# A change to a kernel

A Trainium2 kernel in raw Bass. Each change is traced through the code before it is run; then its result is given, and at the end why.

## The inputs

From the reference program:

~~~python
D_MODEL = 2048
BATCH = 1
SEQ = 256
DEPTH = 2
HEAD_DIM = 128
N_SB_HEADS = D_MODEL // (2 * HEAD_DIM)
N_FOX_HEADS = D_MODEL // (2 * HEAD_DIM)
SB_WIDTH = N_SB_HEADS * HEAD_DIM
FOX_WIDTH = N_FOX_HEADS * HEAD_DIM
IN_WIDTH = 3 * SB_WIDTH + 3 * FOX_WIDTH + N_FOX_HEADS
N_MLA_HEADS = 16
Q_LORA_RANK = 512
KV_LORA_RANK = 512
QK_NOPE_DIM = 128
QK_ROPE_DIM = 64
QK_HEAD_DIM = QK_NOPE_DIM + QK_ROPE_DIM
V_HEAD_DIM = 128
DOWN_WIDTH = Q_LORA_RANK + KV_LORA_RANK + QK_ROPE_DIM
D_FF = 4 * D_MODEL
BLOCK_Q = 128
ROPE_THETA = 10000.0
EPS = 1e-6
FORGET_BIAS_CENTER = 3.0
N_EVEN = (DEPTH + 1) // 2
N_ODD = DEPTH // 2
kernel_name = "hybrid_stickbreak_fox_mla_sqrelu"
_drawn_inputs = setup_inputs
def setup_inputs(seed: int = 0) -> dict:
    key = jax.random.key(seed)
    ks = jax.random.split(key, 24)
    def dense(k, shape, fan_in):
        return jax.random.normal(k, shape, jnp.float32) * (fan_in ** -0.5)
    def gain(k, shape):
        return 1.0 + 0.02 * jax.random.normal(k, shape, jnp.float32)
    x = jax.random.normal(ks[0], (BATCH, SEQ, D_MODEL), jnp.float32)
    offsets = jax.random.randint(ks[1], (BATCH, 1), 0, 2048, dtype=jnp.int32)
    positions = offsets + jnp.arange(SEQ, dtype=jnp.int32)[None, :]
    return {
        "x": x,
        "positions": positions,
        "ln_mix_g": gain(ks[2], (DEPTH, D_MODEL)),
        "ln_mlp_g": gain(ks[3], (DEPTH, D_MODEL)),
        "sf_w_in": dense(ks[4], (N_EVEN, D_MODEL, IN_WIDTH), D_MODEL),
        "sf_b_f": FORGET_BIAS_CENTER + 0.1 * jax.random.normal(ks[5], (N_EVEN, N_FOX_HEADS), jnp.float32),
        "fox_q_g": gain(ks[6], (N_EVEN, HEAD_DIM)),
        "fox_k_g": gain(ks[7], (N_EVEN, HEAD_DIM)),
        "sf_w_o": dense(ks[8], (N_EVEN, SB_WIDTH + FOX_WIDTH, D_MODEL), SB_WIDTH + FOX_WIDTH),
        "mla_w_down": dense(ks[9], (N_ODD, D_MODEL, DOWN_WIDTH), D_MODEL),
        "mla_q_a_g": gain(ks[10], (N_ODD, Q_LORA_RANK)),
        "mla_kv_a_g": gain(ks[11], (N_ODD, KV_LORA_RANK)),
        "mla_w_uq": dense(ks[12], (N_ODD, Q_LORA_RANK, N_MLA_HEADS * QK_HEAD_DIM), Q_LORA_RANK),
        "mla_w_ukv": dense(ks[13], (N_ODD, KV_LORA_RANK, N_MLA_HEADS * (QK_NOPE_DIM + V_HEAD_DIM)), KV_LORA_RANK),
        "mla_q_g": gain(ks[14], (N_ODD, QK_HEAD_DIM)),
        "mla_k_g": gain(ks[15], (N_ODD, QK_HEAD_DIM)),
        "mla_w_o": dense(ks[16], (N_ODD, N_MLA_HEADS * V_HEAD_DIM, D_MODEL), N_MLA_HEADS * V_HEAD_DIM),
        "mlp_w_up": dense(ks[17], (DEPTH, D_MODEL, D_FF), D_MODEL),
        "mlp_w_down": dense(ks[18], (DEPTH, D_FF, D_MODEL), D_FF),
    }
def setup_inputs(seed=0):
    import zlib
    import numpy as np
    out = dict(_drawn_inputs(seed))
    spreads = {}
    factors = {'ln_mix_g': 3.981,
     'sf_b_f': 40.848,
     'fox_q_g': 8.0,
     'fox_k_g': 8.0,
     'mla_q_a_g': 8.0,
     'mla_kv_a_g': 8.0,
     'mla_q_g': 8.0,
     'mla_k_g': 8.0}
    for name, (base, spread) in spreads.items():
        noise = np.random.default_rng([zlib.crc32(name.encode()), seed]).standard_normal(out[name].shape)
        drawn = base * np.exp(spread * noise) if base else spread * noise
        out[name] = __import__('jax').numpy.asarray(drawn.astype(out[name].dtype))
    for name, factor in factors.items():
        out[name] = (out[name] * factor).astype(out[name].dtype)
    return out
~~~

## The kernel

This version passes the check below. Parts that the changes do not touch are left out, as marked.

~~~python
from contextlib import ExitStack
import math
import numpy as np
import concourse.bass as bass
from concourse import mybir
F32 = mybir.dt.float32
F32R = mybir.dt.float32r
I32 = mybir.dt.int32
ALU = mybir.AluOpType
ACT = mybir.ActivationFunctionType
AX_X = mybir.AxisListType.X
P = 128
T = 256
TT = T // P
D = 2048
KT = D // P
HD = 128
NHG = 8
D_FF = 8192
NB = D_FF // D
RANK = 512
NOPE, ROPE = 128, 64
HALF = ROPE // 2
# ... lines 24 to 29 left out
N = 512
AHEAD = 4
# ... lines 32 to 51 stand in the diff
    for c in range(4):
        second.append((f"o{c}", "cols", full("mla_w_o", c * N)))
    return first, second
MIX0, MIX1 = plan_chunks()
FAST_QUADS = 0, 1, 3, 4, 6, 7
PLAIN_QUADS = 2, 5
# ... lines 58 to 74 left out
    first = block_load(layer, b0) + 20 + 2 * l
    return (first, first + 1) if first % SLOTS != SLOTS - 1 else (first + 1, first)
def block_plan(layer, b0):
    load = block_load(layer, b0)
# ... lines 79 to 95 left out
    def put(n, kind, load, half, count=0):
        out[n] = (kind, load, half, kind in ("raw", "b22") and load not in seen, count)
        if kind in ("raw", "b22"):
# ... lines 99 to 109 left out
PIECES = all_pieces()
# ... lines 111 to 114 left out
        for _, kts, _, _, width in loads:
# ... lines 116 to 119 left out
def shape_of(n):
    return SHAPES.get(n, (2, N))
# ... lines 122 to 125 left out
        n += 2 * len(loads)
    return out
# ... lines 128 to 133 stand in the diff
LAST_TURNS = tuple(quad_at(8) + j for j in (3, 5, 7))
LAST_TURN_BANK = 0, 4, 6
GAIN_COL = (0, 32, 16, 48)
# ... lines 137 to 139 left out
def rows_bank(no):
    return 2 * ((no if no < len(ROWS0) else no - len(ROWS0)) % 2)
# ... lines 142 to 145 left out
def plan_steps():
    plan = {}
# ... lines 148 to 162 stand in the diff
    for e in range(4):
        at(min(o + e + 3, o + 5), ("out", 12 + e))
# ... lines 165 to 175 left out
    at(AT0["q2"] + 3, ("cum", 0))
    at(13, ("sines", 0))
# ... lines 178 to 185 stand in the diff
    for g in range(8):
        b = [AT1[f"ukv{g + i}"] if g + i < 8 else AT1["o0"] for i in range(2)]
# ... lines 188 to 207 left out
    for at_, chunks in ((AT0, MIX0), (AT1, MIX1)):
        for name, kind, loads in chunks:
            if name == "q0":
# ... lines 211 to 219 stand in the diff
    plan[AT1["o0"] - 1].sort(key=lambda step: ("turn", "rows", "probs", "squares", "split").index(step[0]))
    for n in [*range(P_MIX0, P_MLP0), *range(P_MIX1, P_MLP1)]:
# ... lines 222 to 229 left out
def steps_after(n):
    return STEPS.get(n, [])
# ... lines 232 to 238 stand in the diff
            return ctx.enter_context(nc.sbuf_tensor(name, shape, dt))
        def sem(name):
            return ctx.enter_context(nc.semaphore(name))
# ... lines 242 to 244 left out
        raw = sb("raw", [P, SLOTS, 4 * N])
        halves = sb("halves", [P, SLOTS, 2, 2 * N], F32R)
        with nc.sbuf_tensor("sd_nat", [P, 4, 2, P], F32R) as sd_nat:
            pass
        nat = sb("nat", [P, 2, TT, N])
        with nc.sbuf_tensor("mix_r", [P, 8192], F32R) as mix_r:
            pass
        mix = sb("mix", [P, 8192])
# ... lines 253 to 258 left out
        ident = sb("ident", [P, P])
# ... lines 260 to 271 left out
        fl = sb("fl", [P, 3, TT, NHG])
# ... lines 273 to 276 left out
        rope_c = sb("rope_c", [P, 2, TT, ROPE])
        rope_s = sb("rope_s", [P, 2, TT, ROPE])
        kpe_ss = sb("kpe_ss", [P, TT])
        st = sb("st", [P, 4, 8])
# ... lines 281 to 283 left out
        r_tok = sb("r_tok", [P, TT])
# ... lines 285 to 290 left out
        v_tok = mix[:, 4096:6144].rearrange("p (b s n) -> p b s n", b=2, s=TT)
# ... lines 292 to 294 left out
        kv_tok = mix[:, 3072:6144].rearrange("p (b s h w n) -> p b s h w n", b=3, s=TT, h=2, w=2)
        q_tok = mix[:, 6144:6912].rearrange("p (s h n) -> p s h n", s=TT, h=2)
        k_tok = mix[:, 6912:7424].rearrange("p (s h n) -> p s h n", s=TT, h=2)
# ... lines 298 to 304 stand in the diff
        cum_i, cum_j = mix_r[:, 7168:7424], mix[:, 7424:7680]
        log_f4 = mix[:, 7680:7936].rearrange("p (s b n) -> p s b n", s=TT, b=4)
        pick = mix[:, 7936:7944]
        kpe = side[:, 0].rearrange("p (s n) -> p s n", s=TT)
        kpe_r = side[:, 1].rearrange("p (s n) -> p s n", s=TT)
        kpe_t = side[:, 2].rearrange("p (s n) -> p s n", s=TT)
# ... lines 311 to 328 left out
        psum = ctx.enter_context(nc.psum_tensor("psum", [P, 8, N], F32))
        SCORES, PROBS, OUT, TURN = psum[:, 4], psum[:, 5], psum[:, 6], psum[:, 7]
# ... lines 331 to 333 left out
        raw_loaded = [sem(f"raw_loaded{i}") for i in range(SLOTS)]
        x_loaded = [sem(f"x_loaded{s}") for s in range(FIRST)]
        first_turned, first_hi, first_split = sem("first_turned"), sem("first_hi"), sem("first_split")
        first_loaded = [sem(f"first_loaded{i}") for i in range(HALVED)]
# ... lines 338 to 343 stand in the diff
        right_read = sem("right_read")
        consts = sem("consts")
# ... lines 346 to 349 left out
        split_done = sem("split_done")
        x_added = sem("x_added")
# ... lines 352 to 358 stand in the diff
        turned, turn_read = sem("turned"), sem("turn_read")
        c_turned, c_hi, c_ready = sem("c_turned"), sem("c_hi"), sem("c_ready")
# ... lines 361 to 374 left out
        joint_copied, combined = sem("joint_copied"), sem("combined")
        half_summed, x_half, out_stored = sem("half_summed"), sem("x_half"), sem("out_stored")
# ... lines 377 to 384 stand in the diff
            kind, load, half, _, _ = PIECES[n]
            if kind == "b22":
                return raw[:, load % SLOTS, half * size + N:(half + 1) * size]
# ... lines 388 to 403 stand in the diff
                     (mla_kv_a_g.rearrange("a (k p) -> (a k) p", p=P), 38, 4),
                     (fox_q_g, 32, 1), (fox_k_g, 33, 1), (mla_q_g[:, 0:NOPE], 42, 1), (mla_k_g[:, 0:NOPE], 43, 1)]
        @block.sync
        def _(sp_):
            def free_slot(load, extra=0):
                if load >= SLOTS:
                    sp_.wait_ge(lo_done, LAST_OF[load - SLOTS] + 1 + extra)
                    if not isinstance(extra, int):
                        sp_.nop()
            def straight(chunks, load):
                for _, _, loads in chunks:
                    for matrix, kts, row, col, width in loads:
                        free_slot(load)
                        dst = raw[:, load % SLOTS, 0:kts * width].rearrange("p (k n) -> p k n", k=kts)
                        src = matrices[matrix][row:row + kts * P, col:col + width].rearrange("(k p) n -> p k n", p=P)
                        if load < HALVED:
                            sp_.dma_start(dst[:, 0:2], src[:, 0:2]).then_inc(first_loaded[load], 16)
# ... lines 421 to 426 stand in the diff
                        if load == HALVED:
                            load_x(FIRST - 1)
                        if load == 4:
                            for src, first, count in gain_rows:
                                sp_.dma_start(gain_in[1][first:first + count], src).then_inc(gains_loaded, 16)
                            sp_.dma_start(pos_i[:], positions[0].rearrange("(s p) -> p s", p=P),
                                          allow_slow_non_contiguous=True).then_inc(pos_loaded, 16)
                            for dst, src in ((rope_g[:, 0, :], mla_q_g[0, NOPE:QKD]),
                                             (rope_g[:, 1, :], mla_k_g[0, NOPE:QKD]), (b_f[:], sf_b_f[0])):
                                sp_.dma_start(dst, src.partition_broadcast(P)).then_inc(vecs_loaded, 16)
            def mlp_block(layer, b0):
                w_up, w_down = mlp_w_up[layer], mlp_w_down[layer]
                load0 = block_load(layer, b0)
                def fetch(load, src):
                    free_slot(load)
                    sp_.dma_start(raw[:, load % SLOTS].rearrange("p (k n) -> p k n", k=4),
                                  src.rearrange("(k p) n -> p k n", p=P)).then_inc(raw_loaded[load % SLOTS], 16)
# ... lines 444 to 480 left out
        def _(pool):
            made = [0]
            def own(ins):
                made[0] += 1
                ins.then_inc(const_step, 1)
                pool.wait_ge(const_step, made[0])
# ... lines 487 to 554 left out
            for g in range(8):
                pool.wait_ge(rows_read, ROWS1[f"uq{g}"] + 1)
# ... lines 557 to 581 left out
        def _(act):
            own_steps = [0]
            def own(ins):
                own_steps[0] += 1
                ins.then_inc(act_step, 1)
                act.wait_ge(act_step, own_steps[0])
            def split_hi(n):
                kind, load, half, first, count = PIECES[n]
                if load < HALVED and kind == "raw":
# ... lines 591 to 596 stand in the diff
                    act.wait_ge(pieces_used, n - SLOTS + 1)
                nc.scalar.copy(half_piece(n, 0), raw_piece(n)).then_inc(hi_done, 1)
            powers = [0]
            def power(m):
# ... lines 601 to 603 left out
                nc.scalar.activation(st[:, 2, 0:m], st[:, 3, 0:m], ACT.Exp, scale=-0.5).then_inc(rows_ln, 1)
            act.dma_start(gain_in[0], ln_mix_g.rearrange("l (k p) -> (l k) p", p=P)).then_inc(gain0_loaded, 16)
            act.preload_act_table_set("natural_log_exp_and_others")
            def square_x(tt):
# ... lines 608 to 644 left out
            def evict(dst, src, scale=None):
                if scale is None:
                    return nc.scalar.copy(dst, src)
                return nc.scalar.activation(dst, src, ACT.Copy, scale=scale)
            def square_rows(pairs):
                for src, junk, total, scale in pairs:
# ... lines 651 to 678 stand in the diff
            def late_squares(no):
                act.wait_ge(rows_read, no + 1)
                square_rows([(q_tok[:, tt, e], sq_tok[:, 2 * tt + e], st[:, 0, 2 * tt + e:1 + 2 * tt + e], None)
                             for tt in range(TT) for e in range(2)])
                power(8)
            def wide_rows(name, last_piece, no):
# ... lines 685 to 693 stand in the diff
                elif name[:2] == "uq":
                    if int(name[2]):
                        act.wait_ge(turned, 16 + 3 * int(name[2]))
                    if name != "uq7":
                        square_rows([(banks[tt][:, e * QKD:(e + 1) * QKD], sq_tok[:, 2 * tt + e],
                                      st[:, 0, 2 * tt + e:1 + 2 * tt + e], None) for tt in range(TT) for e in range(2)])
                elif name in ("q2", "k2", "q3", "k3"):
                    square_rows([(banks[tt][:, e * HD:(e + 1) * HD], mix[:, 6144 + (4 * tt + e) * HD:6144 + (4 * tt + e + 1) * HD],
                                  st[:, 0, 4 * tt + e:4 * tt + e + 1], r_tok[:, tt:tt + 1]) for tt in range(TT) for e in range(4)])
                for tt in range(TT):
# ... lines 704 to 715 stand in the diff
                        ins = evict(q_tok[:, tt].rearrange("p h n -> p (h n)"), banks[tt][:, 0:2 * QKD])
                return ins
            def cum():
                act.wait_ge(cum_done, 1)
                nc.scalar.copy(cum_i, TURN[:, 0:T]).then_inc(cum_hi, 1)
            def turn(t):
                if t < 16:
                    act.wait_ge(turned, t + 1)
                    g, what, half = t // 4, (t % 4) // 2, t % 2
                    dst = (qT, kT)[what][:, g % 2, 2 * half:2 * half + 2]
                    scale = ((SB_SCALE, None), (q_gain[:, 0:1], gains[:, 65:66]))[g // 2][what]
                    evict(dst, TURN.rearrange("p (h t) -> p h t", h=2), scale).then_inc(turn_read, 1)
            def turn_c(n):
                act.wait_ge(c_turned, n + 1)
                for i in range(2):
                    k = 2 * n + i
                    col = (70 if n < 2 else 66) + k % 4
# ... lines 733 to 735 left out
            def scores(n):
# ... lines 737 to 742 left out
                else:
                    act.wait_ge(max_ready, n - NHG + 1)
# ... lines 745 to 748 left out
            def probs(n):
# ... lines 750 to 753 left out
                else:
                    act.wait_ge(probs_turned, n + 1)
                    nc.scalar.copy(w_t(b), PROBS[:, 0:3 * P]).then_inc(probs_t, 1)
            def head_out(n):
                act.wait_ge(out_done, n + 1)
                if not out_on_pool(n):
                    nc.scalar.copy(a[:, n % KT, 0], head_bank(n)[:, 0:T]).then_inc(out_hi, 1)
                else:
                    if n >= 18:
                        act.wait_ge(out_ready, n - 1)
                    nc.scalar.copy(o_buf[:, n % 2], head_bank(n)[:, 0:T]).then_inc(out_copied, 1)
            def right_half(set_, end):
                act.wait_ge(pieces_used, end)
                nc.scalar.copy(s_buf, psum[:, 4 * set_:4 * set_ + 4, T:2 * T]).then_inc(right_read, 1)
            def mixer(chunks, start, rows_no, norm):
                n = start
                for name, kind, loads in chunks:
                    for j in range(2 * len(loads)):
                        for what, arg in steps_after(n):
# ... lines 773 to 776 left out
                            elif what == "turn_x":
                                if arg == 3:
                                    turned_x(norm - 1, 3, DOWN_BANK[3])
                                else:
                                    turned_x(norm, arg, out_bank(arg))
                            elif what == "rows":
# ... lines 783 to 790 stand in the diff
                                square_x(arg)
                            elif what == "first_x":
                                first_x(arg)
# ... lines 794 to 807 left out
            def token_sums_hi(no, i):
                act.wait_ge(a_step, 24 * no + 4 * i + 4)
                nc.scalar.copy(sd_of(i)[:, :, 0], a_sum).then_inc(sd_hi, 1)
            def mlp_block(layer, b0):
                base, no = block_base(layer, b0), block_no(layer, b0)
                for c in range(4):
# ... lines 814 to 822 left out
                    nc.scalar.copy(a[:, 4 * c:4 * c + 4, 0, :], y_buf).then_inc(y_hi, 1)
# ... lines 824 to 844 left out
        def _(dve):
            own_steps = [0]
            def own(ins):
                own_steps[0] += 1
                ins.then_inc(dve_step, 1)
                dve.wait_ge(dve_step, own_steps[0])
# ... lines 851 to 930 left out
            def first_r():
# ... lines 932 to 934 left out
                v.tensor_tensor(r_tok[:], st[:, 3, 0:TT], st[:, 2, 0:TT], ALU.mult).then_inc(r_ready, 1)
            def cum():
# ... lines 937 to 940 left out
                v.tensor_tensor(cum_i[rows_of[1]], TURN[rows_of[1], 0:T], cum_i[rows_of[1]].bitcast(F32), ALU.subtract)
                v.tensor_scalar(cum_j[rows_of[2]], cum_i[rows_of[2]].bitcast(F32), -1.0, None, ALU.mult)
                own(v.tensor_tensor(cum_j[rows_of[3]], cum_i[rows_of[3]].bitcast(F32), TURN[rows_of[3], 0:T], ALU.subtract))
# ... lines 944 to 950 stand in the diff
                    dve.wait_ge(logf_in, 1)
                    dve.wait_ge(logf_ln, 1)
# ... lines 953 to 958 left out
                elif name in ("q2", "k2", "q3", "k3"):
                    w = nat[:, "qk".index(name[0])].rearrange("p s (h n) -> p (s h) n", n=HD)
                    dve.wait_ge(squared, 1 + ("q2", "k2", "q3", "k3").index(name))
                    power(8, 1.0 / HD)
                    dve.wait_ge(rows_read, no + 1)
                    own(v.tensor_tensor(st[:, 3], st[:, 3], st[:, 2], ALU.mult))
                    v.tensor_tensor(w, w, st[:, 3].unsqueeze(2).broadcast_to([P, 8, HD]), ALU.mult)\
# ... lines 966 to 974 stand in the diff
                    v.tensor_tensor(w, w, st[:, 3, 0:TT].unsqueeze(2).broadcast_to([P, TT, N]), ALU.mult)\
# ... lines 976 to 993 stand in the diff
                    power(8, 1.0 / QKD)
                    v.tensor_tensor(st[:, 3], st[:, 3], st[:, 2], ALU.mult).then_inc(rk_ready, 1)
                    dve.wait_ge(rk_ready, g + 1)
                    dve.wait_ge(rows_read, no + 1)
# ... lines 998 to 1003 left out
            def norm_rows():
# ... lines 1005 to 1007 left out
                v.tensor_tensor(r_tok[:], st[:, 3, 0:TT], st[:, 2, 0:TT], ALU.mult).then_inc(r_ready, 1)
            def turn(t):
                dve.wait_ge(turned, t + 1)
                g, what = (t - 16) // 3, (t - 16) % 3
                src = TURN.rearrange("p (h t) -> p h t", h=2)
# ... lines 1013 to 1068 left out
            def mixer(chunks, start, rows_no, norm):
                n = start
                for name, kind, loads in chunks:
                    for j in range(2 * len(loads)):
                        fill = any(what == "scores" for what, _ in steps_after(n))
                        if kind == "cols" and j == 2 * len(loads) - 1:
                            c = int(name[1])
                            dve.wait_ge(pieces_used, n + 1)
# ... lines 1077 to 1083 left out
                        for what, arg in steps:
# ... lines 1085 to 1110 left out
                            elif what == "norm_rows":
                                norm_rows()
# ... lines 1113 to 1119 stand in the diff
                dve.wait_ge(sq_done, 4 + 8 * layer)
                own(v.tensor_reduce(st[:, 0, 0:TT], ss_c[:], AX_X, ALU.add))
                own(v.tensor_scalar(st[:, 1, 0:TT], st[:, 0, 0:TT], 1.0 / D, EPS, ALU.mult, ALU.add))
                own(v.reciprocal(r2_tok[:], st[:, 1, 0:TT]))
            def weight_sums(layer, b0, m):
                q = FAST_QUADS[m]
                one, _ = pair_loads(layer, b0, q // 2)
                dve.wait_ge(raw_loaded[one % SLOTS], 16 * (one // SLOTS + 1))
# ... lines 1128 to 1131 left out
                v.tensor_tensor(t[:, 0], b11, u[:, 1], ALU.add).then_inc(t_step, 1)
                dve.wait_ge(t_step, stepped_count(layer, b0, m) - 1)
                v.tensor_tensor(t[:, 1], b21, t[:, 0], ALU.add).then_inc(t_step, 1)
# ... lines 1135 to 1257 left out
        def _(pe):
            mm = nc.tensor.matmul
            def piece_rows(n, kt0, total_kts, bank0, src):
                kts, width = shape_of(n)
                hi = half_piece(n, 0).rearrange("p (k n) -> p k n", k=kts)
                lo = half_piece(n, 1).rearrange("p (k n) -> p k n", k=kts)
                for i in range(kts):
                    k = kt0 + i
                    for tt in range(TT):
                        bank = psum[:, bank0 + tt, 0:width]
                        x_hi = src(k, 0)[:, tt * P:(tt + 1) * P]
                        x_lo = src(k, 1)[:, tt * P:(tt + 1) * P]
                        mm(bank, x_hi, hi[:, i], start=(k == 0), stop=False)
                        mm(bank, x_hi, lo[:, i], start=False, stop=False)
                        last = mm(bank, x_lo, hi[:, i], start=False, stop=(k == total_kts - 1))
                return last
            def last_piece(n, kt0, bank0, src):
                hi = half_piece(n, 0).rearrange("p (k n) -> p k n", k=2)
                lo = half_piece(n, 1).rearrange("p (k n) -> p k n", k=2)
                for tt in range(TT):
                    for i in range(2):
# ... lines 1279 to 1281 left out
                        last = mm(psum[:, bank0 + tt], x_lo, hi[:, i], start=False, stop=(i == 1))
                    if tt == 0:
                        last.then_inc(half_summed, 1)
                return last
            def first_piece(bank0):
# ... lines 1287 to 1297 left out
                pe.wait_ge(lo_done, 1)
                for k in range(2):
# ... lines 1300 to 1323 stand in the diff
                    for group in COL_GROUPS:
                        for which in ((0, 1) if k == 0 else (1, 0)):
                            for m in group:
                                bank = psum[:, 4 * set_ + m]
                                cols = slice(i * N + m * P, i * N + (m + 1) * P)
                                if which == 0:
                                    last = mm(bank, half_piece(n, 0)[:, cols], src[:, k].rearrange("p s t -> p (s t)"),
                                              start=(k == 0), stop=(k == KT - 1))
                                else:
                                    last = mm(bank[:, T:2 * T], half_piece(n, 1)[:, cols], src[:, k, 0],
# ... lines 1334 to 1341 left out
            nc.tensor.transpose(psum[:, 7, 0:32], gain_in[0], ident[0:32, 0:32]).then_inc(gains_turned, 1)
            def turn_x(c, bank):
# ... lines 1344 to 1409 left out
            def scores(n):
# ... lines 1411 to 1426 left out
                if n < 16:
# ... lines 1428 to 1432 left out
                    mm(second, cum_i[:, P:T], minus_cum, start=False, stop=True).then_inc(scores_done, 1)
                else:
# ... lines 1435 to 1437 left out
                    mm(second, qr[:, P:T], kr, start=False, stop=True).then_inc(scores_done, 1)
# ... lines 1439 to 1455 left out
            def head_out(n):
# ... lines 1457 to 1465 left out
                elif held:
# ... lines 1467 to 1473 stand in the diff
                    vs = [kv_tok[:, g % 3, tt, e, 1] for tt in range(TT)]
                mm(head_bank(n)[:, 0:T], vs[0], w_t(b)[:, 0:2 * P], start=True, stop=False)
                mm(head_bank(n)[:, P:T], vs[1], w_t(b)[:, 2 * P:3 * P], start=False, stop=True).then_inc(out_done, 1)
            def mixer(chunks, start, rows_no, splits0, heads0, norm):
                n = start
                for name, kind, loads in chunks:
                    count = 2 * len(loads)
                    latent = name[:2] in ("uk", "uq")
                    total = 4 if latent else KT
                    if kind != "cols":
# ... lines 1484 to 1490 stand in the diff
                        if c < 2:
                            pe.wait_ge(rows_read, (len(ROWS0) if heads0 == 0 else len(ROWS0) + len(ROWS1)) - 1 + c)
                        else:
                            pe.wait_ge(split_done, splits0 + 4 + c - 1)
                    for j in range(count):
                        kts, _ = shape_of(n)
                        if n == 0:
                            first_piece(rows_bank(no)).then_inc(pieces_used, 1)
# ... lines 1499 to 1502 left out
                        if kind == "cols":
                            if c == 0:
                                pe.wait_ge(out_ready, heads0 + 2 * j + 2)
                            last = piece_rows(n, j * kts, total, out_bank(c), lambda k, s: a[:, k, s])
                        elif latent:
                            src = 0 if name[:3] == "ukv" else 4
                            pe.wait_ge(c_ready, 2 if src == 0 else 4)
                            last = piece_rows(n, j * kts, total, rows_bank(no), lambda k, s, src=src: latent_tile(src + k)[:, s])
                        else:
                            if norm == 1:
# ... lines 1513 to 1522 stand in the diff
                                if arg == 3:
                                    pe.wait_ge(x_added, NORM_ADDED[norm - 1] + 4)
                                    turn_x(3, DOWN_BANK[3])
                                else:
                                    pe.wait_ge(x_added, NORM_ADDED[norm] + arg + 1)
                                    turn_x(arg, out_bank(arg))
                            elif what == "first_x":
# ... lines 1530 to 1537 stand in the diff
                                {"turn": turn, "turn_c": turn_c, "scores": scores, "probs": probs,
                                 "out": head_out}[what](arg)
# ... lines 1540 to 1547 left out
            def fast_quad(n, q, added):
                first, last = q == FAST_QUADS[0], q == FAST_QUADS[-1]
                of = sd_of(FAST_QUADS.index(q))
                s1, s2, s3, s4 = (tuple(of[:, i, s] for s in range(2)) for i in range(4))
                for i, parts in enumerate((((X1, tokens(2 * q, 0), 0), (X2, tokens(2 * q + 1, 0), 1)),
# ... lines 1553 to 1560 left out
                    ins.then_inc(pieces_used, 1)
            def plain_quad(n, q):
                first, last = q == PLAIN_QUADS[0], q == PLAIN_QUADS[-1]
                for i, banks in enumerate(((X2, X4), (X3, X8))):
# ... lines 1565 to 1569 left out
                    ins.then_inc(pieces_used, 1)
# ... lines 1571 to 1629 left out
def kernel(**inputs):
# ... lines 1631 to 1636 left out
    for name in _INS:
        arr = _np.ascontiguousarray(inputs[name])
        arrays[f"in_{name}"] = arr
        args.append(nc.dram_tensor(f"in_{name}", arr.shape, _mybir.dt.from_np(arr.dtype), kind="ExternalInput").ap())
# ... lines 1641 to 1644 left out
~~~

## The check

Each version is built for the chip and then run in the instruction-level simulator with its race detector on. The run must end, and the outputs must be finite and agree with the reference within bounds. A version can fail by a data race, a semaphore race, a deadlock, NaN or inf, wrong values, a read of memory that it has not written, or a refusal by the build. The simulator fills memory that was never written with NaN and refuses most reads of bytes that still belong to an earlier tile.

## Change 1, to the kernel above

~~~diff
--- before.py
+++ after.py
@@ -32,20 +32,24 @@
 SLOTS = 4
 COL_GROUPS = ((0, 1), (2, 3))
 GROUPS = 4
+CKV = (RANK + ROPE) // 2
 def plan_chunks():
     def full(matrix, col, width=N, k_tiles=KT):
         return [(matrix, 4, 4 * P * l, col, width) for l in range(k_tiles // 4)]
     first = []
     for g in range(GROUPS):
-        if g == 2:
-            first.append(("f", "narrow", [("w_in", KT, 0, 6 * NHG * HD, NHG)]))
         for j, what in enumerate("qkv"):
-            first.append((f"{what}{g}", "rows", full("w_in", (3 * (g // 2) + j) * NHG * HD + (g % 2) * N)))
+            col = (3 * (g // 2) + j) * NHG * HD + (g % 2) * N
+            if what == "v" and g == 1:
+                first.append(("v1a", "rows", full("w_in", col, N // 2)))
+                first.append(("v1b", "rows", full("w_in_f", col + N // 2, N // 2 + NHG)))
+            else:
+                first.append((f"{what}{g}", "rows", full("w_in", col)))
     for c in range(4):
         first.append((f"o{c}", "cols", full("w_o", c * N)))
-    second = [("ckv", "rows", full("w_down", RANK)),
-              ("cq", "rows", full("w_down", 0)),
-              ("kpe", "narrow", [("w_down", KT, 0, 2 * RANK, ROPE)])]
+    second = [("ckva", "rows", full("w_down", RANK, CKV)),
+              ("ckvb", "rows", full("w_down", RANK + CKV, CKV)),
+              ("cq", "rows", full("w_down", 0))]
     for g in range(8):
         second.append((f"ukv{g}", "rows", full("w_ukv", g * N, N, 4)))
         second.append((f"uq{g}", "rows", full("w_uq", g * 2 * QKD, 2 * QKD, 4)))
@@ -128,6 +132,7 @@
 AT0, AT1 = chunk_starts(MIX0, P_MIX0), chunk_starts(MIX1, P_MIX1)
 ROWS0 = {c[0]: n for n, c in enumerate(x for x in MIX0 if x[1] != "cols")}
 ROWS1 = {c[0]: n + len(ROWS0) for n, c in enumerate(x for x in MIX1 if x[1] != "cols")}
+LATENT = {"ckva": (0, 0, CKV), "ckvb": (0, CKV, RANK - CKV), "cq": (1, 0, RANK)}
 UP0, UP1 = 0, 4 * NB
 ADDED_WO0, ADDED_MLP0, ADDED_WO1, ADDED_MLP1 = 0, 4, 4 + 4 * NB, 8 + 4 * NB
 DOWN_BANK = (4, 6, 0, 2)
@@ -148,15 +153,15 @@
     def at(n, *steps):
         plan.setdefault(n, []).extend(steps)
     base = [AT0[f"q{g}"] for g in range(GROUPS)]
+    def in_group(g, p):
+        return base[g] + (p if g != 1 or p < 16 else 16 + 2 * (p - 16))
     for g in range(GROUPS):
         for e in range(4 if g else 0):
             h = 4 * (g - 1) + e
             for what, j in (("scores", 0), ("probs", 2), ("out", 4)):
-                at(base[g] + 6 * e + j, (what, h))
-        at(base[g] + 12, ("turn", 4 * g))
-        at(base[g] + 14, ("turn", 4 * g + 1))
-        at(base[g] + 20, ("turn", 4 * g + 2))
-        at(base[g] + 22, ("turn", 4 * g + 3))
+                at(in_group(g, 6 * e + j), (what, h))
+        for t, p in enumerate((12, 14, 20, 22)):
+            at(in_group(g, p), ("turn", 4 * g + t))
     o = AT0["o0"]
     for e in range(4):
         at(o + e + 2, ("probs", 12 + e))
@@ -178,8 +183,8 @@
     for o in (AT0["o0"], AT1["o0"]):
         for c in range(3):
             at(o + 8 * (c + 1) + 2, ("turn_x", c))
-    at(AT1["ckv"] + 2, ("turn_x", 3))
-    at(AT1["ckv"] + 4, ("norm_rows", 0))
+    at(AT1["ckva"] + 2, ("turn_x", 3))
+    at(AT1["ckva"] + 5, ("norm_rows", 0))
     at(AT1["cq"] + 3, ("turn_c", 0))
     at(AT1["cq"] + 5, ("turn_c", 1))
     at(AT1["ukv0"], ("turn_c", 2), ("turn_c", 3))
@@ -211,9 +216,6 @@
                 pass
             elif kind == "rows":
                 at(at_[name] + 2 * len(loads) - 1, ("rows", name))
-            elif kind == "narrow":
-                at(at_[name] + 1, ("narrow", name))
-                at(at_[name] + 2, ("rows", name))
     at(AT1["o0"] - 1, ("squares", "uq7"))
     for n in (AT0["o0"] - 1, AT0["o0"] + 5, AT1["o0"] - 1, AT1["o0"] + 5):
         at(n, ("split", 0))
@@ -232,7 +234,7 @@
 def build(nc, x, positions, ln_mix_g, ln_mlp_g, sf_w_in, sf_b_f, fox_q_g, fox_k_g, sf_w_o,
           mla_w_down, mla_q_a_g, mla_kv_a_g, mla_w_uq, mla_w_ukv, mla_q_g, mla_k_g, mla_w_o,
           mlp_w_up, mlp_w_down, out):
-    matrices = {"w_in": sf_w_in[0], "w_o": sf_w_o[0], "w_down": mla_w_down[0], "w_ukv": mla_w_ukv[0],
+    matrices = {"w_in": sf_w_in[0], "w_in_f": sf_w_in[0], "w_o": sf_w_o[0], "w_down": mla_w_down[0], "w_ukv": mla_w_ukv[0],
                 "w_uq": mla_w_uq[0], "mla_w_o": mla_w_o[0]}
     with ExitStack() as ctx:
         def sb(name, shape, dt=F32):
@@ -298,7 +300,6 @@
         q_rot = mix[:, 7424:7936].rearrange("p (w s h n) -> p w s h n", w=2, s=TT, h=2)
         k_rot = mix[:, 7936:8192].rearrange("p (s h n) -> p s h n", s=TT, h=2)
         o_buf = nat[:, 1, :, T:2 * T]
-        narrow_t = nat[:, 0, 0]
         sq_tok = nat[:, 0].rearrange("p s n -> p (s n)")[:, 0:4 * QKD].rearrange("p (m n) -> p m n", m=4)
         gain_in = nat[0:32, 0, 0, 0:P], nat[0:44, 0, 1, 0:P]
         sd = mix_r[:, 0:4096].rearrange("p (q i s t) -> p q i s t", q=4, i=4, s=2)
@@ -338,6 +339,7 @@
         gain0_loaded = sem("gain0_loaded")
         pos_loaded, gains_loaded, vecs_loaded = sem("pos_loaded"), sem("gains_loaded"), sem("vecs_loaded")
         hi_done, lo_done = sem("hi_done"), sem("lo_done")
+        f_loaded = sem("f_loaded")
         pieces_used = sem("pieces_used")
         r_ready = sem("r_ready")
         rows_read, cols_read = sem("rows_read"), sem("cols_read")
@@ -352,7 +354,6 @@
         sq_done = sem("sq_done")
         rows_stat, rows_ln = sem("rows_stat"), sem("rows_ln")
         squared = sem("squared")
-        narrow_out, narrow_done = sem("narrow_out"), sem("narrow_done")
         normed = sem("normed")
         trig_args, trig_done, rope_ready = sem("trig_args"), sem("trig_done"), sem("rope_ready")
         logf_in, logf_abs, logf_ln, logf_ready = sem("logf_in"), sem("logf_abs"), sem("logf_ln"), sem("logf_ready")
@@ -377,8 +378,6 @@
         block = ctx.enter_context(nc.Block())
         def flat(kts, width):
             return kts * width
-        def narrow(n):
-            return shape_of(n)[1] in (NHG, ROPE)
         def raw_piece(n):
             kts, width = shape_of(n)
             size = flat(kts, width)
@@ -388,16 +387,9 @@
             if kind[0] == "t":
                 pair = u_sum[U_BUFFER[load]] if kind == "t13" else v_sum[load % 2]
                 return pair.rearrange("p i n -> p (i n)")
-            piece = raw[:, load % SLOTS, half * size:(half + 1) * size]
-            return piece.rearrange("p (k n) -> p k n", k=kts) if narrow(n) else piece
-        def narrow_piece(n):
-            kts, width = shape_of(n)
-            return halves[:, n % SLOTS].rearrange("p w n -> p (w n)")[:, 0:2 * kts * width]\
-                .rearrange("p (k w n) -> p k w n", k=kts, w=2)
+            return raw[:, load % SLOTS, half * size:(half + 1) * size]
         def half_piece(n, which):
             kts, width = shape_of(n)
-            if narrow(n):
-                return narrow_piece(n)[:, :, which]
             return halves[:, n % SLOTS, which, 0:N if PIECES[n][0] == "b22" else flat(kts, width)]
         gain_rows = [(ln_mlp_g.rearrange("l (k p) -> (l k) p", p=P), 0, 32),
                      (mla_q_a_g.rearrange("a (k p) -> (a k) p", p=P), 34, 4),
@@ -421,6 +413,11 @@
                             load_x(2 * load + 1)
                             sp_.dma_start(dst[:, 2:4], src[:, 2:4]).then_inc(raw_loaded[load], 16)
                             load_x(2 * load + 2)
+                        elif matrix == "w_in_f":
+                            sp_.dma_start(dst[:, :, 0:N // 2], src[:, :, 0:N // 2]).then_inc(raw_loaded[load % SLOTS], 16)
+                            gates = matrices[matrix][row:row + kts * P, 6 * NHG * HD:]
+                            sp_.dma_start(dst[:, :, N // 2:width], gates.rearrange("(k p) n -> p k n", p=P))\
+                               .then_inc(f_loaded, 16)
                         else:
                             sp_.dma_start(dst, src).then_inc(raw_loaded[load % SLOTS], 16)
                         load += 1
@@ -591,6 +588,8 @@
                     act.wait_ge((raw_loaded if half else first_loaded)[load], 16)
                 elif first:
                     act.wait_ge(raw_loaded[load % SLOTS], 16 * (load // SLOTS + 1))
+                    if AT0["v1b"] <= n < AT0["q2"]:
+                        act.wait_ge(f_loaded, 16 * (load - AT0["v1b"] // 2 + 1))
                 elif count:
                     act.wait_ge(u_summed[load % 2] if kind == "t13" else t_step, count)
                 if n >= SLOTS:
@@ -651,28 +650,16 @@
                     ins = nc.scalar.activation(junk, src, ACT.Square, accum_out=total,
                                                **({} if scale is None else {"scale": scale}))
                 ins.then_inc(squared, 1)
-            def narrow_copy(name, last_piece, no):
-                act.wait_ge(pieces_used, last_piece + 1)
-                width = shape_of(last_piece)[1]
-                nc.scalar.copy(narrow_t[0:2 * width], psum[0:2 * width, rows_bank(no)]).then_inc(narrow_out, 1)
             def rows(name, last_piece, no):
-                if name in ("f", "kpe"):
-                    act.wait_ge(narrow_done, 1 + (name == "kpe"))
-                    act.wait_ge(r_ready, 1 + (name == "kpe"))
-                    for tt in range(TT):
-                        dst, width = (fl[:, 0, tt], NHG) if name == "f" else (kpe[:, tt], ROPE)
-                        ins = evict(dst, psum[:, rows_bank(no) + 1, tt * width:(tt + 1) * width], r_tok[:, tt:tt + 1])
-                else:
-                    ins = wide_rows(name, last_piece, no)
-                ins.then_inc(rows_read, 1)
-                if name == "f":
+                wide_rows(name, last_piece, no).then_inc(rows_read, 1)
+                if name == "v1b":
                     act.wait_ge(logf_in, 1)
                     own(nc.scalar.activation(fl[:, 2], fl[:, 1], ACT.Abs))
                     own(nc.scalar.activation(fl[:, 0], fl[:, 2], ACT.Exp, scale=-1.0))
                     nc.scalar.activation(fl[:, 2], fl[:, 0], ACT.Ln, bias=1.0).then_inc(logf_ln, 1)
                 if name in ("q2", "k2", "q3", "k3"):
                     power(8)
-                elif name in ("ckv", "cq"):
+                elif name in ("ckvb", "cq"):
                     power(TT)
                 elif name[:2] == "uq" and name != "uq7":
                     power(8)
@@ -685,9 +672,11 @@
                 act.wait_ge(pieces_used, last_piece + 1)
                 act.wait_ge(r_ready, 1 + (no >= len(ROWS0)))
                 banks = [psum[:, rows_bank(no) + tt] for tt in range(TT)]
-                if name in ("ckv", "cq"):
-                    square_rows([(banks[tt], mix[:, 7168 + tt * N:7168 + (tt + 1) * N], st[:, 0, tt:tt + 1],
-                                  r_tok[:, tt:tt + 1]) for tt in range(TT)])
+                if name in LATENT:
+                    cols = LATENT[name][2]
+                    part = TT if name == "ckvb" else 0
+                    square_rows([(banks[tt][:, 0:cols], mix[:, 7168 + tt * N:7168 + tt * N + cols],
+                                  st[:, 0, part + tt:part + tt + 1], r_tok[:, tt:tt + 1]) for tt in range(TT)])
                 elif name[:3] == "ukv":
                     square_rows([(banks[tt][:, 2 * e * HD:2 * e * HD + NOPE], nat[:, 1, tt, e * NOPE:(e + 1) * NOPE],
                                   st[:, 0, 4 + 2 * tt + e:5 + 2 * tt + e], None) for tt in range(TT) for e in range(2)])
@@ -704,12 +693,18 @@
                     r = r_tok[:, tt:tt + 1]
                     if name[0] in "qk":
                         ins = evict(nat[:, "qk".index(name[0]), tt], banks[tt], r)
+                    elif name in ("v1a", "v1b"):
+                        half = name == "v1b"
+                        ins = evict(v_tok[:, 1, tt, half * N // 2:(half + 1) * N // 2], banks[tt][:, 0:N // 2], r)
+                        if half:
+                            ins = evict(fl[:, 0, tt], banks[tt][:, N // 2:N // 2 + NHG], r)
                     elif name[0] == "v":
                         ins = evict(v_tok[:, int(name[1]) % 2, tt], banks[tt], r)
-                    elif name == "ckv":
-                        ins = evict(nat[:, 0, tt], banks[tt], r)
-                    elif name == "cq":
-                        ins = evict(nat[:, 1, tt], banks[tt], r)
+                    elif name in LATENT:
+                        which, col, cols = LATENT[name]
+                        ins = evict(nat[:, which, tt, col:col + cols], banks[tt][:, 0:cols], r)
+                        if name == "ckvb":
+                            ins = evict(kpe[:, tt], banks[tt][:, cols:cols + ROPE], r)
                     elif name[:3] == "ukv":
                         ins = evict(kv_tok[:, int(name[3]) % 3, tt].rearrange("p h w n -> p (h w n)"), banks[tt])
                     else:
@@ -783,8 +778,6 @@
                                 rows(arg, n, rows_no[arg])
                             elif what == "squares":
                                 late_squares(rows_no[arg])
-                            elif what == "narrow":
-                                narrow_copy(arg, n, rows_no[arg])
                             elif what == "first_r":
                                 power(TT)
                             elif what == "square_x":
@@ -944,7 +937,7 @@
                 v.tensor_scalar(cum_i[64:P], cum_j[64:P], 0.0, 1.0, ALU.mult, ALU.add).then_inc(cum_ready, 1)
             normed_no = [0]
             def rows(name, no):
-                if name == "f":
+                if name == "v1b":
                     dve.wait_ge(rows_read, no + 1)
                     bias = b_f[:].unsqueeze(1).broadcast_to([P, TT, NHG])
                     v.tensor_tensor(fl[:, 1], fl[:, 0], bias, ALU.add).then_inc(logf_in, 1)
@@ -966,9 +959,11 @@
                      .then_inc(normed, 1)
                     normed_no[0] += 1
                     dve.wait_ge(normed, normed_no[0])
-                elif name in ("ckv", "cq"):
-                    w = nat[:, ("ckv", "cq").index(name)]
-                    dve.wait_ge(squared, 5 + (name == "cq"))
+                elif name in ("ckvb", "cq"):
+                    w = nat[:, ("ckvb", "cq").index(name)]
+                    dve.wait_ge(squared, 6 + (name == "cq"))
+                    if name == "ckvb":
+                        own(v.tensor_tensor(st[:, 0, 0:TT], st[:, 0, 0:TT], st[:, 0, TT:2 * TT], ALU.add))
                     power(TT, 1.0 / RANK)
                     own(v.tensor_tensor(st[:, 3, 0:TT], st[:, 3, 0:TT], st[:, 2, 0:TT], ALU.mult))
                     dve.wait_ge(rows_read, no + 1)
@@ -976,18 +971,17 @@
                      .then_inc(normed, 1)
                     normed_no[0] += 1
                     dve.wait_ge(normed, normed_no[0])
-                elif name == "kpe":
-                    dve.wait_ge(rows_read, no + 1)
-                    own(v.tensor_tensor(kpe_t, kpe, kpe, ALU.mult))
-                    own(v.tensor_reduce(kpe_ss[:], kpe_t, AX_X, ALU.add))
-                    v.tensor_tensor(kpe_r, kpe, rope_c[:, 1], ALU.mult)
-                    v.tensor_tensor(kpe_t[:, :, 0:HALF], kpe[:, :, HALF:ROPE], rope_s[:, 1, :, 0:HALF], ALU.mult)
-                    own(v.tensor_tensor(kpe_t[:, :, HALF:ROPE], kpe[:, :, 0:HALF], rope_s[:, 1, :, HALF:ROPE], ALU.mult))
-                    own(v.tensor_tensor(kpe_r, kpe_r, kpe_t, ALU.add))
+                    if name == "ckvb":
+                        own(v.tensor_tensor(kpe_t, kpe, kpe, ALU.mult))
+                        own(v.tensor_reduce(kpe_ss[:], kpe_t, AX_X, ALU.add))
+                        v.tensor_tensor(kpe_r, kpe, rope_c[:, 1], ALU.mult)
+                        v.tensor_tensor(kpe_t[:, :, 0:HALF], kpe[:, :, HALF:ROPE], rope_s[:, 1, :, 0:HALF], ALU.mult)
+                        own(v.tensor_tensor(kpe_t[:, :, HALF:ROPE], kpe[:, :, 0:HALF], rope_s[:, 1, :, HALF:ROPE], ALU.mult))
+                        own(v.tensor_tensor(kpe_r, kpe_r, kpe_t, ALU.add))
                 elif name[:2] == "uq":
                     g = int(name[2])
                     q = q_tok.rearrange("p s h n -> p (s h) n")
-                    dve.wait_ge(squared, 6 + 2 * g + 2)
+                    dve.wait_ge(squared, 7 + 2 * g + 2)
                     own(v.tensor_tensor(st[:, 0, 4:8].rearrange("p (s h) -> p s h", s=TT),
                                         st[:, 0, 4:8].rearrange("p (s h) -> p s h", s=TT),
                                         kpe_ss[:].unsqueeze(2).broadcast_to([P, TT, 2]), ALU.add))
@@ -1113,7 +1107,7 @@
                             elif what == "turn":
                                 if arg >= 16:
                                     turn(arg)
-                            elif what not in ("narrow", "square_x", "squares"):
+                            elif what not in ("square_x", "squares"):
                                 {"turn_c": turn_c, "probs": probs, "out": head_out}[what](arg)
                         n += 1
             def inverse_square(layer):
@@ -1300,24 +1294,6 @@
                     for tt in range(TT):
                         last = mm(psum[:, bank0 + tt], h[:, k, 0, tt * P:(tt + 1) * P], lo[:, k], start=False, stop=False)
                 return last
-            def piece_narrow(n, kt0, no):
-                for i in range(shape_of(n)[0]):
-                    k = kt0 + i
-                    w = narrow_piece(n)[:, i].rearrange("p w n -> p (w n)")
-                    last = mm(psum[0:w.shape[1], rows_bank(no)], w, h[:, k].rearrange("p s t -> p (s t)"),
-                              start=(k == 0), stop=(k == KT - 1))
-                return last
-            def narrow_back(name, no):
-                width = NHG if name == "f" else ROPE
-                pe.wait_ge(narrow_out, 1 + (name == "kpe"))
-                terms = [(s, w) for s in range(2) for w in range(2)]
-                for tt in range(TT):
-                    for s, w in terms:
-                        ins = mm(psum[:, rows_bank(no) + 1, tt * width:(tt + 1) * width],
-                                 narrow_t[0:2 * width, s * T + tt * P:s * T + (tt + 1) * P],
-                                 ident[0:2 * width, w * width:(w + 1) * width],
-                                 start=((s, w) == terms[0]), stop=((s, w) == terms[-1]))
-                ins.then_inc(narrow_done, 1)
             def piece_cols(n, j, set_, src):
                 for i in range(2):
                     k = 2 * j + i
@@ -1467,7 +1443,7 @@
                     pe.wait_ge(out_ready, held)
                 if n < 16:
                     g, e = n // 4, n % 4
-                    pe.wait_ge(rows_read, ROWS0[f"v{g}"] + 1)
+                    pe.wait_ge(rows_read, ROWS0["v1b" if g == 1 else f"v{g}"] + 1)
                     vs = [v_tok[:, g % 2, tt, e * HD:(e + 1) * HD] for tt in range(TT)]
                 else:
                     g, e = (n - 16) // 2, n % 2
@@ -1484,7 +1460,7 @@
                         no = rows_no[name]
                         if no >= 2:
                             pe.wait_ge(rows_read, no - 1)
-                        if name == "ckv":
+                        if name == "ckva":
                             pe.wait_ge(split_done, splits0 + 1)
                     else:
                         c = int(name[1])
@@ -1513,10 +1489,7 @@
                                 pe.wait_ge(first_split, min(FIRST, kts * (j + 1) // 2))
                             else:
                                 pe.wait_ge(split_done, splits0 + min(4, (kts * (j + 1) + 3) // 4))
-                            if kind == "rows":
-                                last = piece_rows(n, j * kts, total, rows_bank(no), lambda k, s: h[:, k, s])
-                            else:
-                                last = piece_narrow(n, j * kts, no)
+                            last = piece_rows(n, j * kts, total, rows_bank(no), lambda k, s: h[:, k, s])
                         last.then_inc(pieces_used, 1)
                         for what, arg in steps_after(n):
                             if what == "turn_x":
@@ -1530,8 +1503,6 @@
                                 first_x(arg)
                             elif what == "gains":
                                 other_gains()
-                            elif what == "rows" and arg in ("f", "kpe"):
-                                narrow_back(arg, rows_no[arg])
                             elif what == "cum":
                                 cum()
                             elif what in ("turn", "turn_c", "scores", "probs", "out"):
~~~

### Trace

1. The hunks, in order.
   - `plan_chunks`: v1 becomes v1a (width 256) and v1b (264); ckv and kpe become ckva and ckvb (288 each, `CKV`); f and kpe narrow chunks go.
   - `LATENT`, `in_group`: column table and stretched step positions in group 1.
   - `norm_rows` moves to ckva+5; narrow steps go.
   - `w_in_f`, new semaphore `f_loaded`; `narrow_t`, `narrow_out`, `narrow_done` and the narrow views go.
   - `straight`: two DMAs for each v1b load, on `raw_loaded[slot]` and `f_loaded`.
   - `split_hi`: wait on `f_loaded`.
   - ACT `rows`, `wide_rows`: squares of 288/224 columns, evictions to `v_tok`, `fl`, `nat`, `kpe`.
   - DVE `rows`: log-f under v1b; `st` sum and kpe work under ckvb; `squared` counts.
   - PE: narrow matmuls go; waits renamed.

2. Chunk shapes. v1a has 4 loads of 4x256 = 1024 columns, v1b 4x264 = 1056, ckva/ckvb 4x288 = 1152; a `raw` slot has 2048. A half piece is 512, 528 or 576 elements, and `halves` gives 1024. PSUM takes 288 of 512 columns in a bank. ckva covers w_down columns 512..799, ckvb 800..1087 = 224 latent + 64 rope, and DOWN_WIDTH is 1088. All fit.

3. Numbering. MIX0 row chunks: formerly 12 + f = 13, now 11 + 2 = 13. MIX1: ckv, cq, kpe become ckva, ckvb, cq, still 3. So `len(ROWS0)`, `r_ready` thresholds and bank alternation keep their sizes. Loads in MIX0 go from 65 to 68 and in MIX1 from 41 to 44. Does `pair_loads` tolerate the shift? Its branch handles `first % SLOTS == SLOTS - 1` and otherwise keeps order; the block size itself is left out, but the function is written from `load % SLOTS`, so no fault is visible.

4. Group 1 steps. base[1] = 24, v1a 40..47, v1b 48..55, q2 at 56. For e=3, p = 18, 20, 22 map to 20, 24, 28, thus n = 44, 48, 52; turns 20 and 22 also land at 48 and 52, still after k1's rows at 39. Everything stays below 56. Relative order is that of the other groups.

5. v1 evictions. `half * N // 2` gives 0 and 256, ends 256 and 512, so the two halves of `v_tok[:, 1]` are both written. PE `head_out` waits for `ROWS0["v1b"] + 1`, which is the second half's count; `rows_read` is incremented by ACT in order. `fl[:, 0, tt]` takes bank columns 256..263, the gate columns. ACT increments `rows_read` before waiting `logf_in`, and DVE waits `rows_read` before supplying it, so there is no cycle. `cum` at q2+3 comes after n=55.

6. Latent squares. `squared` runs q2..k3 as 1..4, ckva 5, ckvb 6, cq 7, ukv0 8, uq0 9. DVE waits 6 + (cq), giving 6 and 7, and 7 + 2g + 2 = 9 for uq0. Each agrees. ckva writes `st[:, 0, 0:2]`, ckvb `st[:, 0, 2:4]`, and DVE adds them after `squared` 6 with `own`. Could ckva's squares overrun `norm_rows`, which also uses `st`? `wide_rows` first waits `r_ready` 2, the last update of `norm_rows`. Closed.

7. kpe. ckvb evicts `banks[tt][:, 224:288]` into `kpe` before the `rows_read` increment; DVE waits `rows_read, no + 1` before the normalisation, then does the kpe block with the same `own` barriers as the removed branch. `normed` still counts four head rows and two latents. cq's squares overwrite `st[:, 0, 0:2]` only after ACT's `power(TT)` for ckvb; its printed tail reads `st[:, 3, 0:m]` and the leading wait is left out, though `rows_stat` serves it.

8. The gate load. For v1b, `src[:, :, 0:N // 2]` is columns 2816..3071 of w_in, and `gates` is 6144..6151, 8 wide. The destination `dst[:, :, 256:264]` is disjoint from the first DMA. `first` marks one raw piece per load, so the wait falls once a load. AT0["v1b"] = 48, loads 24..27, slots 0..3. ACT waits `16 * (load - 24 + 1)`: 16, 32, 48, 64.

9. Which increments can meet `f_loaded >= 16`? All four gate DMAs carry `.then_inc(f_loaded, 16)`. Before load 25's gate DMA SP runs only `free_slot(25)`, which waits `lo_done` for load 21's last piece; load 26 waits for load 22, load 27 for load 23. None waits for load 24's gate DMA or for ACT's wait at piece 48. Pieces of loads 22 and 23 are split before piece 48, so all four gate DMAs may be in flight together while ACT sits at `f_loaded` 16.

10. Does one issuing queue order them? The Trainium skill's DMA page says that completion is not FIFO per issuing engine, and that two in-flight DMAs sharing a semaphore let a wait for 16(k+1) pass before DMA k has fully landed. So 16 can be composed of parts of load 24's and load 25's counts, and ACT can then copy `raw` slot 0 with some gate columns not landed. The `raw_loaded` wait covers only the first DMA, on another semaphore; it says nothing about the gate bytes.

11. Comparison with the other semaphores. `raw_loaded` is one per slot and `first_loaded` one per load below `HALVED`, and a slot is reused only after its split, so each has one DMA in flight. For `f_loaded` the intermediate thresholds 16, 32 and 48 are waited on while later increments are unordered. Only the wait for 64 is exact.

12. Remaining places. Removing the narrow path takes `narrow_out`/`narrow_done` waits together with all their readers. `dst` for gates has contiguous runs of 32 bytes, and `fl` and `kpe` are written by ACT from PSUM, which is legal. No new name is read before its writer.

13. Weighing. Counts, shapes and banks close. The lasting fault is the shared `f_loaded` with intermediate thresholds over up to four DMAs in flight, which is a semaphore race at piece 48, present whatever the timing of the data. The stale gate read that could follow is only possible. A semaphore race report is the forecast; the remaining doubt is whether the detector treats DMAs of one queue as ordered.

Verdict before the run: it fails with a semaphore race (chance of passing: 22 in 100).

### Result

The version failed with a semaphore race.

~~~text
SemaphoreRace: Activation (I-1562) waits for semaphore $124 f_loaded >= 16, which can be met by SP (I-120) (incremented it to 16) and also by SP (I-126) (incremented it to 48): on hardware the wait may pass after either.
~~~

## Trying a fix

Steps 9 to 11 found it: Activation's I-1562 waits for `f_loaded` >= 16, which SP's I-120 raises to 16 and I-126 to 48. Each gate load needs a counter of its own. Slots 0 to 3 each take one `v1b` load, so one semaphore per slot suffices without delaying SP.

~~~diff
--- before.py
+++ after.py
@@ -340,5 +340,5 @@
         pos_loaded, gains_loaded, vecs_loaded = sem("pos_loaded"), sem("gains_loaded"), sem("vecs_loaded")
         hi_done, lo_done = sem("hi_done"), sem("lo_done")
-        f_loaded = sem("f_loaded")
+        f_loaded = [sem(f"f_loaded{i}") for i in range(SLOTS)]
         pieces_used = sem("pieces_used")
         r_ready = sem("r_ready")
@@ -418,5 +418,5 @@
                             gates = matrices[matrix][row:row + kts * P, 6 * NHG * HD:]
                             sp_.dma_start(dst[:, :, N // 2:width], gates.rearrange("(k p) n -> p k n", p=P))\
-                               .then_inc(f_loaded, 16)
+                               .then_inc(f_loaded[load % SLOTS], 16)
                         else:
                             sp_.dma_start(dst, src).then_inc(raw_loaded[load % SLOTS], 16)
@@ -590,5 +590,5 @@
                     act.wait_ge(raw_loaded[load % SLOTS], 16 * (load // SLOTS + 1))
                     if AT0["v1b"] <= n < AT0["q2"]:
-                        act.wait_ge(f_loaded, 16 * (load - AT0["v1b"] // 2 + 1))
+                        act.wait_ge(f_loaded[load % SLOTS], 16)
                 elif count:
                     act.wait_ge(u_summed[load % 2] if kind == "t13" else t_step, count)
~~~

Loads 24 to 27 map to slots 0 to 3, so each semaphore gets exactly one increment of 16 and its only printed wait asks for 16. No later gate load can meet it. The patch adds three semaphores; the reported index 124 leaves room under 256. What remains is a fault that the first one hid, such as a race or a wrong value around the latent squares, the `kpe` work or a left-out line that still assumes the old chunks. Chance of passing: 82 in 100.

The patched version passed the check.

The run passed. It confirms that one semaphore per slot removes the race and that no second fault the check can see was hidden behind it; it does not show how a chip behaves, since the patched version was not run on one. The patch cures the fault: each wait for 16 now has one gate DMA that can meet it. SP gains no wait, and both DMAs of each `v1b` load stay. Its cost is three more semaphores.

## Why change 1 failed

The deciding rule is the Trainium skill's DMA page: completion is not FIFO per issuing engine, and two in-flight DMAs sharing a semaphore let a wait for 16·(k+1) pass early. A chip could be harmed too: that page reports stale partitions on trn2 in such a case; here the stale columns would be gate columns (not run). In the kernel before the change the `f` load used the per-slot `raw_loaded`.

The trace in hindsight. Steps 9 and 10 decided it, and both hold. Recounted: pieces 48 to 55 are v1b and belong to loads 24 to 27, so of the four thresholds only 64 needs all four DMAs.

Step 13's open doubt is settled for this case: the detector does not treat the increments of these gate DMAs on `f_loaded` as ordered merely because they are issued from one queue. Step 3 rested on left-out lines for the block size, and step 7 on the unseen opening of `power`; the patched version shares both and passed the simulator.

To carry over. When several DMAs raise one semaphore, check for each wait that every increment it does not count is ordered after the wait, or after the increments that it counts. Issue from one queue does not give that order. A wait for the total of several DMAs in flight together is safe; a wait for less than that total is not.
